# A change to a kernel

A Trainium2 kernel in raw Bass. Each change is traced through the code before it is run; then its result is given, and at the end why.

## The inputs

From the reference program:

~~~python
D_MODEL = 1024
BATCH = 1
SEQ = 256
DEPTH = 1
CHUNK = 64
RNN_WIDTH = 1024
RNN_BLOCKS = 16
RNN_BLOCK_DIM = RNN_WIDTH // RNN_BLOCKS
CONV_WIDTH = 4
LRU_C = 8.0
FOX_HEADS = 16
FOX_HEAD_DIM = 64
FOX_WIDTH = FOX_HEADS * FOX_HEAD_DIM
QUERY_BLOCK = 128
N_BRANCHES = 2
IN_COLS = 2 * RNN_WIDTH + 3 * FOX_WIDTH + FOX_HEADS + N_BRANCHES * D_MODEL
N_EXPERTS = 32
TOP_K = 4
D_FF = 1024
SWIGLU_LIMIT = 7.0
SWIGLU_ALPHA = 1.702
RMS_EPS = 1e-6
kernel_name = "hybrid_rglru_fox_moe_block"
_drawn_inputs = setup_inputs
def setup_inputs(seed: int = 0) -> dict:
    key = jax.random.key(seed)
    ks = jax.random.split(key, 24)
    f32 = jnp.float32
    nrm = lambda k, shape, scale: jax.random.normal(k, shape, f32) * scale
    u = jax.random.uniform(ks[9], (RNN_WIDTH,), f32, 0.9, 0.999)
    sig_l = u ** (1.0 / LRU_C)
    lru_lambda = jnp.log(sig_l) - jnp.log1p(-sig_l)
    return {
        "x": nrm(ks[0], (BATCH, SEQ, D_MODEL), 1.0),
        "g_mix": 1.0 + nrm(ks[1], (D_MODEL,), 0.02),
        "w_in": nrm(ks[2], (D_MODEL, IN_COLS), D_MODEL ** -0.5),
        "conv_w": nrm(ks[3], (CONV_WIDTH, RNN_WIDTH), CONV_WIDTH ** -0.5),
        "conv_b": nrm(ks[4], (RNN_WIDTH,), 0.01),
        "w_rg": nrm(ks[5], (RNN_BLOCKS, RNN_BLOCK_DIM, RNN_BLOCK_DIM), RNN_BLOCK_DIM ** -0.5),
        "b_rg": nrm(ks[6], (RNN_WIDTH,), 0.01),
        "w_ig": nrm(ks[7], (RNN_BLOCKS, RNN_BLOCK_DIM, RNN_BLOCK_DIM), RNN_BLOCK_DIM ** -0.5),
        "b_ig": nrm(ks[8], (RNN_WIDTH,), 0.01),
        "lru_lambda": lru_lambda,
        "b_f": 2.0 + nrm(ks[10], (FOX_HEADS,), 0.1),
        "w_lru_out": nrm(ks[11], (RNN_WIDTH, D_MODEL), RNN_WIDTH ** -0.5),
        "w_fox_out": nrm(ks[12], (FOX_WIDTH, D_MODEL), FOX_WIDTH ** -0.5),
        "w_o": nrm(ks[13], (D_MODEL, D_MODEL), D_MODEL ** -0.5),
        "g_ffn": 1.0 + nrm(ks[14], (D_MODEL,), 0.02),
        "w_router": nrm(ks[15], (D_MODEL, N_EXPERTS), D_MODEL ** -0.5),
        "b_router": nrm(ks[16], (N_EXPERTS,), 0.01),
        "w_gate_up": nrm(ks[17], (N_EXPERTS, D_MODEL, 2 * D_FF), D_MODEL ** -0.5),
        "b_gate_up": nrm(ks[18], (N_EXPERTS, 2 * D_FF), 0.01),
        "w_down": nrm(ks[19], (N_EXPERTS, D_FF, D_MODEL), D_FF ** -0.5),
        "b_down": nrm(ks[20], (N_EXPERTS, D_MODEL), 0.01),
        "g_final": 1.0 + nrm(ks[21], (D_MODEL,), 0.02),
    }
def setup_inputs(seed=0):
    import zlib
    import numpy as np
    out = dict(_drawn_inputs(seed))
    spreads = {}
    factors = {'b_rg': 26.616, 'b_ig': 25.74, 'b_gate_up': 8.0, 'b_down': 8.0, 'g_final': 20.972}
    for name, (base, spread) in spreads.items():
        noise = np.random.default_rng([zlib.crc32(name.encode()), seed]).standard_normal(out[name].shape)
        drawn = base * np.exp(spread * noise) if base else spread * noise
        out[name] = __import__('jax').numpy.asarray(drawn.astype(out[name].dtype))
    for name, factor in factors.items():
        out[name] = (out[name] * factor).astype(out[name].dtype)
    return out
~~~

## The kernel

This version passes the check below. Parts that the changes do not touch are left out, as marked.

~~~python
import math
from contextlib import ExitStack
import numpy as np
import concourse.bass as bass
from concourse import mybir
F32 = mybir.dt.float32
F32R = mybir.dt.float32r
I32 = mybir.dt.int32
ALU = mybir.AluOpType
ACT = mybir.ActivationFunctionType
AX = mybir.AxisListType
P = 128
S, D = 256, 1024
TT = S // P
KT = D // P
HEADS, HD = 16, 64
F_REST, F_ROWS = 96, 112
N_EXP, TOP_K, FF = 32, 4, 1024
# ... lines 19 to 24 left out
CC = 256
CHUNK = 2048
MIX_RING = 8
SLOTS = 64
ROUNDS = S // SLOTS
PAIRS = N_EXP // 2
GU_CHUNKS, DN_CHUNKS = KT, KT // 2
EXP_CHUNKS = GU_CHUNKS + DN_CHUNKS
ALL_CHUNKS = N_EXP * EXP_CHUNKS
C_LRU, C_K, C_Q, C_V, C_LG, C_GL, C_GF, C_WL, C_WF, C_WO = (4 * i for i in range(10))
MIX_CHUNKS = 40
W_IN_COL = {C_LRU: 0, C_K: 3072, C_Q: 2048, C_V: 4096, C_LG: 1024, C_GL: 5136, C_GF: 6160}
F_COL = 5120
assert MIX_CHUNKS % MIX_RING == 0
# ... lines 39 to 52 stand in the diff
def hybrid_block(nc, x, g_mix, w_in, conv_w, conv_b, w_rg, b_rg, w_ig, b_ig, lru_lambda, b_f,
                 w_lru_out, w_fox_out, w_o, g_ffn, w_router, b_router, w_gate_up, b_gate_up,
                 w_down, b_down, g_final, out):
    ctx = ExitStack()
    with ctx:
# ... lines 58 to 60 left out
            return ctx.enter_context(nc.psum_tensor(name, [P, 512], F32))
        def sem(name):
            return ctx.enter_context(nc.semaphore(name))
        def alias(name, shape, dt, at):
# ... lines 65 to 71 stand in the diff
            at = where[0]
            where[0] += n
            return at
# ... lines 75 to 96 stand in the diff
        y_lo = alias("y_lo", [P, KT, S], F32R, i_at)
        LG = alias("LG", [P, KT, S], F32, lg_at)
        Q = alias("Q", [P, KT, S], F32, q_at)
        K = alias("K", [P, KT, S], F32, k_at)
        V = alias("V", [P, TT, D], F32, v_at)
# ... lines 102 to 114 stand in the diff
        same_half = sb("same_half", [P, P])
        rows = sb("rows", [NVEC, P])
        vec = sb("vec", [P, NVEC + KT])
        wr_at = room("wr_room", 4 * KT * N_EXP)
        wr = alias("wr", [P, KT, N_EXP], F32, wr_at)
        neg8 = sb("neg8", [F_ROWS, HEADS])
        neg8_r = sb("neg8_r", [F_ROWS, HEADS], F32R)
# ... lines 122 to 124 left out
        bf = sb("bf", [F_ROWS, 1])
# ... lines 126 to 133 left out
        wf = flat(V)[:, 0:KT * F_ROWS].rearrange("p (k n) -> p k n", k=KT)
        fz = flat(LG)[0:F_ROWS, 0:2048].rearrange("p (n s) -> p n s", n=8)
        cumf = fz[:, 7, :]
        cumf_part = alias("cumf_part", [F_ROWS, S], F32R, lg_at + 5 * 4 * S)
        hT32 = I
        mult = flat(lru_pad)[:, 0:2048].rearrange("p (j s) -> p j s", j=KT)
        xs = flat(K).rearrange("p (t d) -> p t d", t=TT)
        a_sq = flat(GL)[:, 0:2048].rearrange("p (j s) -> p j s", j=KT)
        mg = XC
        tmp = GL[:, 0:2, :]
# ... lines 144 to 156 stand in the diff
        bgu_raw, bdn_raw = raw[:, 0:1024], raw[:, 1024:1536]
        bgu = alias("bgu", [P, 1024], F32R, probs_at)
# ... lines 159 to 166 stand in the diff
        actT = gate.rearrange("p (j h s) -> p j h s", h=2, s=SLOTS)
        actT_late = alias("actT_late", [P, 512], F32, bias_at)[:, :].rearrange("p (j h s) -> p j h s", h=2, s=SLOTS)
        Y = flat(x_sb)[:, 1536:2048]
# ... lines 170 to 172 left out
        selW = alias("selW", [P, TT, 2, P], F32, bias_at)
        onehot = alias("onehot", [P, 2, P], F32R, wr_at)
        EW = N_EXP + TOP_K
        lg, rep, top8, msk, expw = (sb(n, [P, TT, w]) for n, w in (("lg", EW), ("rep", EW), ("top8", 8), ("msk", N_EXP), ("expw", N_EXP)))
        tri, ones = (alias(n, [P, P], F32, at)[:, :] for n, at in (("tri", bias_at), ("ones", bias_at + 4 * P)))
# ... lines 178 to 180 left out
        g4 = alias("g4", [4, 2 * P], F32, lg_at)
        gain = vec[:, V_GFFN:V_GFFN + KT].rearrange("p (i m) -> p m i", i=2)
        nothing = stat[:, 68:69]
        pj = [bank("pj0"), bank("pj1")]
        acc_pair = [ctx.enter_context(nc.psum_tensor(n, [P, 1024], F32)) for n in ("s", "pt")]
        ps, (pt, po) = ([both[:, 0:512], both[:, 512:1024]] for both in acc_pair)
        ga, gb = bank("ga"), bank("gb")
        ob = [po, ga]
# ... lines 189 to 195 stand in the diff
        ident_ready, pick_ready, causal_ready, neg8_ready, iota_ready, f_zeroed, tri_ready, ones_ready, gatew_zeroed = (
            sem(n) for n in ("ident_ready", "pick_ready", "causal_ready", "neg8_ready", "iota_ready", "f_zeroed", "tri_ready", "ones_ready",
                             "gatew_zeroed"))
        gp_step, act_step, dve_step = sem("gp_step"), sem("act_step"), sem("dve_step")
        chunk_done = sem("chunk_done")
        hi_ready, lo_front_ready, lo_back_ready = sem("hi_ready"), sem("lo_front_ready"), sem("lo_back_ready")
        act_evac, dve_evac = sem("act_evac"), sem("dve_evac")
        hT32_ready, hT_hi_ready, hT_lo_ready = sem("hT32_ready"), sem("hT_hi_ready"), sem("hT_lo_ready")
        y_hi_ready, y_lo_ready, o_hi_ready, o_lo_ready, m_hi_ready, m_lo_ready = (
            sem(n) for n in ("y_hi_ready", "y_lo_ready", "o_hi_ready", "o_lo_ready", "m_hi_ready", "m_lo_ready"))
        eps_ready, sumsq_ready, rms_ready, xs_ready, vec_psum, vec_ready, hT_psum, wr_ready = (
# ... lines 207 to 212 stand in the diff
        lam_abs, lam_exp, gelu_ready, gl_ready, gf_ready, ylru_ready, scans_done, merged_ready = (
            sem(n) for n in ("lam_abs", "lam_exp", "gelu_ready", "gl_ready", "gf_ready", "ylru_ready", "scans_done", "merged_ready"))
        f_psum, f_exp, cum_ready, s_psum, logits_ready, exp_ready, p_ready, pt_psum, pt_ready, o_psum, o_evac = (
            sem(n) for n in ("f_psum", "f_exp", "cum_ready", "s_psum", "logits_ready", "exp_ready", "p_ready", "pt_psum",
                             "pt_ready", "o_psum", "o_evac"))
        sumsq2, sumsq2_ready, rms2, rs2_ready, bgu_part_ready, bgu_split, rest_row_ready, h2T_psum, h2T_ready, router_psum, neg_top, exp_top, mask_ready, pos_psum = (
            sem(n) for n in ("sumsq2", "sumsq2_ready", "rms2", "rs2_ready", "bgu_part_ready", "bgu_split", "rest_row_ready", "h2T_psum", "h2T_ready", "router_psum", "neg_top",
                             "exp_top", "mask_ready", "pos_psum"))
        comb_ready, maxp_ready, maxT_psum, flag_ready = (
            sem(n) for n in ("comb_ready", "maxp_ready", "maxT_psum", "flag_ready"))
        sel_ready, selw_ready, onehot_ready, gathered, hga_ready, hgb_ready, gate_ready, up_ready, sig_ready, glu_ready, act_ready = (
            sem(n) for n in ("sel_ready", "selw_ready", "onehot_ready", "gathered", "hga_ready", "hgb_ready", "gate_ready",
                             "up_ready", "sig_ready", "glu_ready", "act_ready"))
        selw_transposed, selwt_ready, act_transposed, actT_ready, y_ready, scattered = (
            sem(n) for n in ("selw_transposed", "selwt_ready", "act_transposed", "actT_ready", "y_ready",
# ... lines 228 to 240 left out
        def _(sp):
            for t in range(TT):
                sp.dma_start(x_sb[:, t, :], x[0, t * P:(t + 1) * P, :]).then_inc(x_loaded[t], 16)
            def piece_src(e, m):
                if m < GU_CHUNKS // 2:
                    return w_gate_up[bass.ds(e, 1), 2 * m * P:2 * (m + 1) * P, :].rearrange("e (p i) n -> p (e i n)", i=2)
                j = m - GU_CHUNKS // 2
                return w_down[bass.ds(e, 1), 4 * j * P:4 * (j + 1) * P, :].rearrange("e (p i) n -> p (e i n)", i=4)
            def chunk_src(e, c):
                return piece_src(e, c // 2)[:, c % 2 * CHUNK:(c % 2 + 1) * CHUNK]
            def mix_split(c):
# ... lines 252 to 275 stand in the diff
                    for r0 in (0, F_REST):
                        sp.dma_start(wf[:, :, r0:r0 + HEADS], w_in[:, F_COL:F_COL + HEADS].rearrange("(k p) n -> p k n", p=P)).then_inc(small_loaded, 16)
                        sp.dma_start(bf[r0:r0 + HEADS, :], b_f.rearrange("(h a) -> h a", a=1)).then_inc(small_loaded, 16)
                    sp.dma_start(wr[:, :, :].rearrange("p (m i) n -> p m (i n)", i=2),
# ... lines 280 to 286 stand in the diff
                sp.dma_start(mix[c % MIX_RING].rearrange("p (k n) -> p k n", k=KT),
                             mixer_chunk_src(c)).then_inc(mix_loaded[c % MIX_RING], 16)
                if c == 7:
                    sp.wait_ge(gatew_zeroed, 1)
                    for w, bd in ((w_rg, wrg_bd), (w_ig, wig_bd)):
# ... lines 292 to 306 stand in the diff
            with sp.If(over > 0):
                sp.wait_ge(chunk_done, MIX_CHUNKS + ALL_CHUNKS)
                with sp.Fori(1, ROUNDS) as r:
# ... lines 310 to 316 stand in the diff
                    sp.wait_ge(final_ready, 2 * t + h + 1)
                    sp.dma_start(out[0, t * P:(t + 1) * P, h * 512:(h + 1) * 512],
                                 yo[:, t, h * 512:(h + 1) * 512]).then_inc(out_stored, 16)
            sp.wait_ge(out_stored, 16 * TT * 2)
        @block.gpsimd
        def _(g):
            steps = [0]
            def link(ins):
                steps[0] += 1
                ins.then_inc(gp_step, 1)
                g.wait_ge(gp_step, steps[0])
# ... lines 328 to 367 left out
        def _(act):
            steps = [0]
            def link(ins):
                steps[0] += 1
                ins.then_inc(act_step, 1)
                act.wait_ge(act_step, steps[0])
# ... lines 374 to 401 left out
            def after_chunk(c):
                if c + 2 < MIX_CHUNKS:
                    split(c + 2)
                if c < C_WL:
                    evac(c)
            def first_tap(c):
                act.wait_ge(pad_ready, 1)
                act.wait_ge(act_evac, c + 1)
                for j in (2 * c, 2 * c + 1):
                    act.activation(XC[:, j, :], lru_pad[:, j, 0:S], ACT.Identity, scale=vec[:, V_CONVW + j:V_CONVW + j + 1],
                                   bias=vec[:, V_CONVB + j:V_CONVB + j + 1]).then_inc(tap_ready, 1)
            split(0)
            act.wait_ge(vec_ready, 1)
            for b in range(4):
                act.wait_ge(hT_psum, b + 1)
                for j in (2 * b, 2 * b + 1):
                    ins = act.activation(hT_hi[:, j, :], xT_bank[b][:, j % 2 * S:(j % 2 + 1) * S], ACT.Identity,
                                         scale=vec[:, V_GMIX + j:V_GMIX + j + 1])
# ... lines 420 to 426 left out
            for j in range(KT):
                act.activation(hT32[:, j, :], xT_bank[j // 2][:, j % 2 * S:(j % 2 + 1) * S], ACT.Identity,
                               scale=vec[:, V_GMIX + j:V_GMIX + j + 1]).then_inc(hT32_ready, 1)
# ... lines 430 to 435 left out
            link(act.activation(fz[:, 0, :], ga[0:F_ROWS, 0:S], ACT.Identity, bias=bf[:, 0:1]))
            link(act.activation(fz[:, 1, :], fz[:, 0, :], ACT.Abs))
            act.activation(fz[:, 2, :], fz[:, 1, :], ACT.Exp, scale=-1.0).then_inc(f_exp, 1)
            act.wait_ge(lam_abs, 1)
            act.activation(lam[:, 1, :], lam[:, 0, :], ACT.Exp, scale=-1.0).then_inc(lam_exp, 1)
            for j in range(KT):
                after_chunk(C_K + j)
                act.wait_ge(gates_psum, j + 1)
                b = (ga, gb)[j % 2]
                act.activation(R[:, j, :], b[:, 0:S], ACT.Sigmoid, bias=vec[:, V_BRG + j:V_BRG + j + 1]).then_inc(ri_ready, 1)
# ... lines 446 to 457 stand in the diff
                        n = 2 * (s % 2) + q
                        act.activation(L[:, s % 2, lo:hi], L[:, s % 2, lo:hi], ACT.Exp, scale=1 / math.sqrt(HD),
                                       bias=stat[:, 8 + n:9 + n], accum_out=stat[:, 12 + n:13 + n]).then_inc(exp_ready, 1)
                if s % 2 == 0 and s >= 4:
# ... lines 462 to 468 stand in the diff
                    act.wait_ge(act_evac, C_LG + 4)
                    act.activation(LG[:, :, :], LG[:, :, :], ACT.Gelu_apprx_tanh).then_inc(gelu_ready, 1)
                if s == 10:
                    act.wait_ge(ylru_ready, 1)
                    act.wait_ge(scans_done, 1)
                    act.activation(y_hi[:, :, :], XC[:, :, :], ACT.Identity).then_inc(y_hi_ready, 1)
# ... lines 475 to 477 left out
                if s == 16:
                    act.wait_ge(act_evac, C_GF + 4)
                    act.activation(GF[:, :, :], GF[:, :, :], ACT.Sigmoid).then_inc(gf_ready, 1)
                    act.wait_ge(o_evac, 6)
                    act.activation(hT_hi[:, 0:6, :], Q[:, 0:6, :], ACT.Identity).then_inc(o_hi_ready, 1)
            act.wait_ge(o_psum, HEADS)
            act.activation(Q[:, KT - 1, :], ob[1][:, 0:S], ACT.Identity).then_inc(o_evac, 1)
            act.wait_ge(o_evac, KT)
            act.activation(hT_hi[:, 6:8, :], Q[:, 6:8, :], ACT.Identity).then_inc(o_hi_ready, 1)
# ... lines 487 to 498 stand in the diff
                    split(C_WO + c + 2)
                act.wait_ge(dve_evac, C_WO - C_WL + c + 1)
                for t in range(TT):
# ... lines 502 to 505 left out
                if c == 2:
                    act.wait_ge(late_loaded, 128)
                    act.wait_ge(rest_row_ready, 4)
                    act.activation(bgu_part[:, :], bgu_raw, ACT.Identity, scale=rest_row[:, 0:1]).then_inc(bgu_part_ready, 1)
                    act.activation(bdn_part[:, :], bdn_raw, ACT.Identity, scale=rest_row[:, 0:1]).then_inc(bgu_part_ready, 1)
# ... lines 511 to 525 left out
            def hg_copy(p):
                act.wait_ge(gathered, p * 2 + 1)
                for k in range(KT // 2):
                    ins = act.activation(hg[:, k, :, :], ga[:, k * P:(k + 1) * P].rearrange("p (i s) -> p i s", i=2), ACT.Identity,
                                         scale=gain[:, k // 2, k % 2:k % 2 + 1])
# ... lines 531 to 587 left out
        def _(dve):
            v = nc.vector
            steps = [0]
            def link(ins):
                steps[0] += 1
                ins.then_inc(dve_step, 1)
                dve.wait_ge(dve_step, steps[0])
# ... lines 595 to 612 left out
            def split_lower(c):
                dve.wait_ge(hi_ready, c + 1)
                src = mix[c % MIX_RING].rearrange("p (k n) -> p k n", k=KT)
                for half, ready in ((slice(0, KT // 2), lo_front_ready), (slice(KT // 2, KT), lo_back_ready)):
                    v.tensor_tensor(w_lo[c % 2][:, half, :], src[:, half, :], w_hi[c % 2][:, half, :].bitcast(F32),
                                    ALU.subtract).then_inc(ready, 1)
# ... lines 619 to 682 left out
            v.tensor_tensor(wr_rows, wr_rows, gain.unsqueeze(3).broadcast_to([P, KT // 2, 2, N_EXP]), ALU.mult).then_inc(wr_ready, 1)
            split_lower(10)
            half_log1p_end(fz[:, 3, :], fz[:, 4, :], fz[:, 5, :])
            split_lower(11)
            link(v.tensor_scalar(fz[:, 3, :], fz[:, 0, :], 0.0, None, ALU.min))
            link(v.scalar_tensor_tensor(fz[:, 4, :], fz[:, 5, :], -2.0, fz[:, 3, :], ALU.mult, ALU.add))
            link(v.memset(fz[:, 6, :], 1.0))
            link(v.tensor_tensor_scan(cumf, fz[:, 6, :], fz[:, 4, :], 0.0, ALU.mult, ALU.add))
# ... lines 691 to 697 stand in the diff
            decay(6)
            split_lower(13)
            decay(7)
            dve.wait_ge(cum_ready, 1)
            def merge_lru(c):
                dve.wait_ge(gl_ready, 1)
                dve.wait_ge(chunk_done, C_WL + c + 1)
                v.tensor_tensor(mg[:, 2 * c:2 * c + 2, :], pj[c % 2][:, :].rearrange("p (a s) -> p a s", a=2),
                                GL[:, 2 * c:2 * c + 2, :], ALU.mult).then_inc(dve_evac, 1)
            for s in range(HEADS + 2):
# ... lines 708 to 719 left out
                if s < HEADS:
# ... lines 721 to 723 left out
                    link(v.tensor_tensor(L[:, s % 2, :], ps[s % 2][:, 0:3 * P], causal[:, :], ALU.add))
                    n = 2 * (s % 2)
                    link(v.reduce_max(stat[:, 24:25], L[:, s % 2, 0:P], AX.X))
                    link(v.reduce_max(stat[:, 25:26], L[:, s % 2, P:3 * P], AX.X))
                    v.tensor_scalar(stat[:, 8 + n:10 + n], stat[:, 24:26], -1.0 / math.sqrt(HD), None,
                                    ALU.mult).then_inc(logits_ready, 1)
# ... lines 730 to 752 stand in the diff
                    dve.wait_ge(gelu_ready, 1)
                    v.tensor_tensor(XC[:, :, :], XC[:, :, :], LG[:, :, :], ALU.mult).then_inc(ylru_ready, 1)
                if s == 11:
                    dve.wait_ge(ylru_ready, 1)
                    dve.wait_ge(y_hi_ready, 1)
                    v.tensor_tensor(y_lo[:, :, :], XC[:, :, :], y_hi[:, :, :].bitcast(F32), ALU.subtract).then_inc(y_lo_ready, 1)
# ... lines 759 to 761 left out
            split_lower(31)
            merge_lru(1)
            dve.wait_ge(o_hi_ready, 2)
            v.tensor_tensor(hT_lo[:, 6:8, :], Q[:, 6:8, :], hT_hi[:, 6:8, :].bitcast(F32), ALU.subtract).then_inc(o_lo_ready, 1)
# ... lines 766 to 772 stand in the diff
                                GF[:, 2 * c:2 * c + 2, :], ALU.mult).then_inc(dve_evac, 1)
# ... lines 774 to 784 stand in the diff
                if C_WO + c + 2 < MIX_CHUNKS:
                    split_lower(C_WO + c + 2)
                dve.wait_ge(chunk_done, C_WO + c + 1)
                v.tensor_tensor(as_read(x2[:, :, c * CC:(c + 1) * CC]), x_sb[:, :, c * CC:(c + 1) * CC].rearrange("q t (n i) -> q t n i", i=2),
                                pj[c % 2][:, :].rearrange("q (t n i) -> q t n i", t=TT, i=2), ALU.add).then_inc(dve_evac, 1)
# ... lines 790 to 792 left out
            v.tensor_reduce(stat[:, 20:22], stat[:, 48:56].rearrange("p (t c) -> p t c", t=TT), AX.X, ALU.add).then_inc(sumsq2_ready, 1)
# ... lines 794 to 926 left out
        def _(pe):
            mm = nc.tensor.matmul
# ... lines 929 to 935 left out
            for j in range(KT):
                for t in range(TT):
                    if j == 0:
                        pe.wait_ge(xs_ready, t + 1)
                    c0 = S * (j % 2) + t * P
                    last = nc.tensor.transpose((ps[0], ps[1], pt, po)[j // 2][:, c0:c0 + P], xs[:, t, j * P:(j + 1) * P], ident[:, :])
                if j % 2:
                    last.then_inc(hT_psum, 1)
            def free_pj(c):
                if c - 2 >= C_WL:
                    pe.wait_ge(dve_evac, c - 1 - C_WL)
                elif c >= 2:
                    pe.wait_ge(act_evac, c - 1)
            def chunk(c):
                g = c // 4 * 4
                b = c % 2
                a_hi, a_lo = (y_hi, y_lo) if g in (C_WL, C_WO) else (hT_hi, hT_lo)
                pe.wait_ge(hi_ready, c + 1)
                pe.wait_ge(lo_front_ready, c + 1)
                free_pj(c)
                for a in range(2):
# ... lines 957 to 972 stand in the diff
                for n, (w, x_) in enumerate(((w_hi, hT_hi), (w_lo, hT_hi), (w_hi, hT_lo))):
                    for a in range(2):
                        for k in range(KT):
# ... lines 976 to 983 left out
                            last = mm((pj[0], gb)[a][:, 0:S], w[0][:, k, a * P:(a + 1) * P], x_[:, k, :],
                                      start=(n == 0 and k == 0), stop=(n == 2 and k == KT - 1))
                last.then_inc(chunk_done, 1)
# ... lines 987 to 992 left out
            for k in range(KT):
                last = mm(ga[0:F_ROWS, 0:S], wf[:, k, :], hT32[:, k, :], start=(k == 0), stop=(k == KT - 1))
            last.then_inc(f_psum, 1)
            for j in range(KT):
# ... lines 997 to 1004 left out
                b = (ga, gb)[j % 2]
                mm(b[:, 0:S], wrg_bd[:, j, :], XC[:, j, :], start=True, stop=True)
                mm(b[:, S:2 * S], wig_bd[:, j, :], XC[:, j, :], start=True, stop=True).then_inc(gates_psum, 1)
            for s in range(HEADS + 2):
                if s < HEADS and s % 2 == 0:
                    if s == 0:
                        pe.wait_ge(cum_ready, 1)
                    if s % 4 == 0:
                        pe.wait_ge(act_evac, C_Q + s // 4 + 1)
# ... lines 1014 to 1027 stand in the diff
                    pe.wait_ge(y_hi_ready, 1)
                    pe.wait_ge(y_lo_ready, 1)
                chunk(C_V + s)
                if 1 <= s <= HEADS:
# ... lines 1032 to 1034 left out
                    for b in range(3):
                        last = nc.tensor.transpose(pt[:, b * P:(b + 1) * P], L[:, (s - 1) % 2, b * P:(b + 1) * P], ident[:, :])
                    last.then_inc(pt_psum, 1)
                if s >= 3 and s % 2:
# ... lines 1039 to 1046 left out
                    for q, t, start in ((0, 0, True), (1, 0, True), (1, 1, False)):
                        for i in range(2):
                            last = mm(ob[j % 2][HD * i:HD * (i + 1), q * P:(q + 1) * P],
# ... lines 1050 to 1116 left out
            def gate_up(i, chunk_at, pair=None):
                for b in range(2):
                    mm(pj[b][:, :], onehot[:, i, :], bgu[:, b * 512:(b + 1) * 512], start=True, stop=False)
                for c in range(GU_CHUNKS):
# ... lines 1121 to 1123 left out
                    for q in range(4):
                        h = SLOTS * (q % 2)
                        last = mm(pj[q // 2][h:h + SLOTS, :], hg[:, c, i, :], w[:, q * 512:(q + 1) * 512],
                                  start=False, stop=(c == GU_CHUNKS - 1))
                    last.then_inc(chunk_done, 1)
            def transpose_selW():
                for i in range(2):
                    for t in range(TT):
                        last = nc.tensor.transpose(pj[1][:, (i * TT + t) * P:(i * TT + t + 1) * P], selW[:, t, i, :], ident[:, :])
                last.then_inc(selw_transposed, 1)
            def transpose_act():
                for j in range(4):
                    last = nc.tensor.transpose(pj[0][:, j * P:(j + 1) * P],
                                               up.rearrange("p (r i) -> p i r", i=4)[:, j, :], ident[:, :])
                last.then_inc(act_transposed, 1)
            def down(i, chunk_at, actT=actT):
                mm(gb[:, :], onehot[:, i, :], bdn[:, :], start=True, stop=False)
                for c in range(DN_CHUNKS):
                    w = chunk_at(GU_CHUNKS + c)
                    for a in range(2):
                        f = 2 * c + a
                        for q in range(2):
                            h = SLOTS * q
                            last = mm(gb[h:h + SLOTS, :], actT[:, f % 4, f // 4, :],
                                      w[:, a * D + q * 512:a * D + (q + 1) * 512], start=False, stop=(f == KT - 1))
                    last.then_inc(chunk_done, 1)
            def scatter(i, t, first=False):
                for q in range(2):
                    h = SLOTS * q
                    last = mm(acc[t][q][:, :], selWT[h:h + SLOTS, i, t * P:(t + 1) * P], Y[h:h + SLOTS, :],
                              start=first, stop=True, skip_group_check=True)
                last.then_inc(scattered, 1)
            pe.wait_ge(sel_ready, 1)
            gather_half(0)
# ... lines 1158 to 1166 stand in the diff
                    return chunk_of(n, c)
                if i == 0:
                    pe.wait_ge(hga_ready, p + 1)
# ... lines 1170 to 1218 left out
            with pe.If(over > 0):
                with pe.Fori(1, ROUNDS) as r:
                    with pe.Fori(0, PAIRS) as p:
                        pair = r * PAIRS + p
                        pe.wait_ge(sel_ready, pair + 1)
                        gather_half(0)
                        gather_half(1)
                        pe.wait_ge(hga_ready, pair + 1)
                        pe.wait_ge(hgb_ready, pair + 1)
                        pe.wait_ge(onehot_ready, pair + 1)
# ... lines 1229 to 1236 stand in the diff
                                pe.wait_ge(selw_ready, pair + 1)
                                transpose_selW()
                            transpose_act()
                            pe.wait_ge(actT_ready, n + 1)
                            pe.wait_ge(selwt_ready, pair + 1)
# ... lines 1242 to 1246 left out
_INS = ["x", "g_mix", "w_in", "conv_w", "conv_b", "w_rg", "b_rg", "w_ig", "b_ig", "lru_lambda", "b_f", "w_lru_out",
        "w_fox_out", "w_o", "g_ffn", "w_router", "b_router", "w_gate_up", "b_gate_up", "w_down", "b_down", "g_final"]
def kernel(**inputs):
# ... lines 1250 to 1253 left out
    for name in _INS:
        a = np.ascontiguousarray(inputs[name])
        arrays[f"in_{name}"] = a
        args.append(nc.dram_tensor(f"in_{name}", a.shape, mybir.dt.from_np(a.dtype), kind="ExternalInput").ap())
# ... lines 1258 to 1261 left out
~~~

## The check

Each version is built for the chip and then run in the instruction-level simulator with its race detector on. The run must end, and the outputs must be finite and agree with the reference within bounds. A version can fail by a data race, a semaphore race, a deadlock, NaN or inf, wrong values, a read of memory that it has not written, or a refusal by the build. The simulator fills memory that was never written with NaN and refuses most reads of bytes that still belong to an earlier tile.

## Change 1, to the kernel above

~~~diff
--- before.py
+++ after.py
@@ -39,14 +39,31 @@
 ORDER = [(e, c) for e in range(N_EXP - 2) for c in range(EXP_CHUNKS)]
 ORDER += [(e, c) for lo, hi in ((0, GU_CHUNKS), (GU_CHUNKS, EXP_CHUNKS)) for e in (N_EXP - 2, N_EXP - 1) for c in range(lo, hi)]
 PLACE = {ec: q for q, ec in enumerate(ORDER)}
-N_SLOTS = 23
 SCRATCH = 1024
-SLOT_OF = [q % N_SLOTS for q in range(ALL_CHUNKS)]
-USER_BEFORE, USES, LAST_USER = [], [], {}
-for _q, _s in enumerate(SLOT_OF):
-    USER_BEFORE.append(LAST_USER.get(_s))
-    USES.append(SLOT_OF[:_q + 1].count(_s))
-    LAST_USER[_s] = _q
+N_PLACES = 23
+PAIR_AT = [1, 3, 5, 7, 9, 21, 19, 11, 13, 15, 17]
+QUAD_AT = [7, 19, 11, 15, 1]
+FIRST = [0] + [p + i for p in PAIR_AT for i in range(2)]
+QUAD_FROM, QUAD_TO = EXP_CHUNKS * 8, EXP_CHUNKS * (N_EXP - 2)
+def plan():
+    loads = [(h, 1, p) for h, p in enumerate(FIRST)] + [(N_PLACES, 1, 0)]
+    for turn, h in enumerate(range(N_PLACES + 1, QUAD_FROM, 2)):
+        loads.append((h, 2, PAIR_AT[turn % len(PAIR_AT)]))
+    for turn, h in enumerate(range(QUAD_FROM, ALL_CHUNKS, 4)):
+        p = QUAD_AT[turn % len(QUAD_AT)]
+        loads += [(h, 4, p)] if h < QUAD_TO else [(h, 2, p), (h + 2, 2, p + 2)]
+    h, _, p = loads.pop()
+    return loads + [(h, 1, p), (h + 1, 1, p + 1)]
+LOADS = plan()
+AFTER, COUNT, LOAD_OF, PLACE_OF, TOTAL = [], [], {}, {}, [0] * N_PLACES
+_last = {}
+for _i, (_h, _n, _p) in enumerate(LOADS):
+    AFTER.append(max((_last.get(_p + _m, -1) for _m in range(_n))))
+    TOTAL[_p] += 1
+    COUNT.append(TOTAL[_p])
+    for _m in range(_n):
+        _last[_p + _m] = _h + _m
+        LOAD_OF[_h + _m], PLACE_OF[_h + _m] = _i, _p + _m
 EARLY = {20: 0, 24: 1, 32: 2, 36: 3}
 NVEC = 72
 V_GMIX, V_CONVW, V_CONVB, V_BRG, V_BIG, V_LAM, V_GFFN = 0, 8, 40, 48, 56, 64, 72
@@ -65,7 +82,7 @@
             return nc.alloc_sbuf_tensor_at(name, shape, dt, offset=at)
         BUF = 4 * CHUNK
         PADDED = 4 * KT * (S + CONV - 1)
-        slab_bytes = 24 * BUF + PADDED
+        slab_bytes = 25 * BUF + PADDED
         sb("slab", [P, slab_bytes // 4])
         where = [nc.sbuf_base - slab_bytes]
         def take(n=BUF):
@@ -75,22 +92,23 @@
         def room(name, n):
             sb(name, [P, n // 4])
             return nc.sbuf_base - n
-        mix_at = [take() for _ in range(MIX_RING)]
+        in_order = ["spare", "spare2", "lg", "k", "v", "q", "mix0", "mix1", "mix2", "mix3", "mix4", "xc", "mix7",
+                    "whi0", "wlo0", "r", "i", "whi1", "wlo1", "mix5", "mix6", "hl", "lp"]
+        place_at = [take(PADDED if n == "lp" else BUF) for n in in_order]
+        at = dict(zip(in_order, place_at))
+        mix_at = [at[f"mix{i}"] for i in range(MIX_RING)]
         mix = [alias(f"mix{i}", [P, CHUNK], F32, at) for i, at in enumerate(mix_at)]
-        whi_at, wlo_at = zip(*((take(), take()) for _ in range(2)))
+        whi_at, wlo_at = ([at[f"{n}{i}"] for i in range(2)] for n in ("whi", "wlo"))
         w_hi = [alias(f"w_hi{i}", [P, KT, CC], F32R, at) for i, at in enumerate(whi_at)]
         w_lo = [alias(f"w_lo{i}", [P, KT, CC], F32R, at) for i, at in enumerate(wlo_at)]
-        k_at, lg_at = take(), take()
-        q_at, v_at = take(), take()
-        hl_at, xc_at = take(), take()
-        lp_at, spare_at = take(PADDED), take()
+        k_at, lg_at, q_at, v_at, hl_at, xc_at, lp_at = (at[n] for n in ("k", "lg", "q", "v", "hl", "xc", "lp"))
         hh_at, x_at = take(), take()
         x_sb = alias("x_sb", [P, TT, D], F32, x_at)
         hT_hi = alias("hT_hi", [P, KT, S], F32R, hh_at)
         hT_lo = alias("hT_lo", [P, KT, S], F32R, hl_at)
         lru_pad = alias("lru_pad", [P, KT, S + CONV - 1], F32, lp_at)
         XC = alias("XC", [P, KT, S], F32, xc_at)
-        r_at, i_at = take(), take()
+        r_at, i_at = at["r"], at["i"]
         R = alias("R", [P, KT, S], F32, r_at)
         I = alias("I", [P, KT, S], F32, i_at)
         y_hi = alias("y_hi", [P, KT, S], F32R, r_at)
@@ -102,13 +120,12 @@
         gl_at = take()
         GL = alias("GL", [P, KT, S], F32, gl_at)
         GF = alias("GF", [P, KT, S], F32, lp_at)
-        spare2_at = room("spare2", BUF)
         probs_at = room("probs", 2 * 4 * 2 * 3 * P)
         L = alias("L", [P, 2, 3 * P], F32, probs_at)
         PT = alias("PT", [P, 2, 3 * P], F32, probs_at + 4 * 2 * 3 * P)
-        bias_at = room("bias", 4 * 3 * P + 4 * S)
+        bias_at = room("bias", 2 * 4 * 3 * P)
         causal = alias("causal", [P, 3 * P], F32, bias_at)
-        cumf_r = alias("cumf_r", [F_ROWS, S], F32R, bias_at + 4 * 3 * P)
+        cumf_r = alias("cumf_r", [F_ROWS, 3 * P], F32R, bias_at + 4 * 3 * P)
         ident = sb("ident", [P, P])
         pick = sb("pick", [P, N_EXP + 2])
         rest_row = sb("rest_row", [P, 1])
@@ -144,13 +161,14 @@
         x2 = alias("x2", [P, TT, D], F32, hh_at)
         def as_read(t):
             return t.rearrange("q t (i n) -> q t n i", i=2)
-        slot_at = [spare_at, spare2_at, lg_at, k_at, v_at, q_at, *mix_at[0:5], hl_at, lp_at, mix_at[5], mix_at[6], xc_at, mix_at[7],
-                   whi_at[0], wlo_at[0], r_at, i_at, whi_at[1], wlo_at[1]]
-        assert len(slot_at) == N_SLOTS
-        slot = [alias(f"slot{i}", [P, CHUNK], F32, at) for i, at in enumerate(slot_at)]
-        END_SLOT = ALL_CHUNKS % N_SLOTS
-        assert END_SLOT >= EXP_CHUNKS
-        yo = slot[END_SLOT + 1].rearrange("p (t d) -> p t d", t=TT)
+        assert [place_at[p] for p in FIRST] == [at[n] for n in (
+            "spare", "spare2", "lg", "k", "v", "q", "mix0", "mix1", "mix2", "mix3", "mix4", "hl", "lp", "mix5", "mix6", "xc",
+            "mix7", "whi0", "wlo0", "r", "i", "whi1", "wlo1")]
+        slot = [alias(f"slot{i}", [P, CHUNK], F32, p) for i, p in enumerate(place_at)]
+        pairs = {i: alias(f"pair{i}", [P, 2 * CHUNK], F32, place_at[i]) for i in sorted({p for _, n, p in LOADS if n == 2})}
+        quads = {i: alias(f"quad{i}", [P, 4 * CHUNK], F32, place_at[i]) for i in QUAD_AT}
+        spill = 7
+        yo = slot[5].rearrange("p (t d) -> p t d", t=TT)
         def h2T_at(k):
             return x_sb[:, k % 2, k // 2 * S:(k // 2 + 1) * S]
         raw = alias("raw", [P, 1536], F32, probs_at)
@@ -159,8 +177,8 @@
         bdn = alias("bdn", [P, 512], F32R, probs_at + 4 * 1024)
         bgu_part = alias("bgu_part", [P, 1024], F32R, gl_at + 4 * 1024)
         bdn_part = alias("bdn_part", [P, 512], F32R, gl_at + 4 * 512)
-        gfin_b = slot[END_SLOT][:, 0:D]
-        junk = [slot[END_SLOT][:, D:2 * D], yo[:, 1, :]]
+        gfin_b = slot[0][:, 0:D]
+        junk = [slot[0][:, D:2 * D], yo[:, 1, :]]
         gate = flat(x_sb)[:, 0:512]
         sig = flat(x_sb)[:, 512:1024]
         up = flat(x_sb)[:, 1024:1536]
@@ -189,7 +207,7 @@
         xT_bank = [ps[0], ps[1], pt, po]
         acc = [[ps[0], ps[1]], [pt, po]]
         mix_loaded = [sem(f"mix{i}_loaded") for i in range(MIX_RING)]
-        loaded = [sem(f"slot{i}_loaded") for i in range(N_SLOTS)]
+        loaded = [sem(f"slot{i}_loaded") for i in range(N_PLACES)]
         x_loaded = [sem(f"x{t}_loaded") for t in range(TT)]
         rows_loaded, gatew_loaded, small_loaded, late_loaded, gfin_loaded = (
             sem(n) for n in ("rows_loaded", "gatew_loaded", "small_loaded", "late_loaded", "gfin_loaded"))
@@ -207,6 +225,7 @@
             sem(n) for n in ("eps_ready", "sumsq_ready", "rms_ready", "xs_ready", "vec_psum", "vec_ready", "hT_psum",
                              "wr_ready"))
         tap_ready = sem("tap_ready")
+        wf_half = sem("wf_half")
         pad_ready, conv_even, conv_ready, gates_psum, ri_ready, loga_ready, tanh_ready, a_ready, mult2_ready, mult_ready = (
             sem(n) for n in ("pad_ready", "conv_even", "conv_ready", "gates_psum", "ri_ready", "loga_ready", "tanh_ready", "a_ready",
                              "mult2_ready", "mult_ready"))
@@ -252,24 +271,32 @@
                 sp.wait_ge(lo_front_ready, c + 1)
                 sp.wait_ge(lo_back_ready, c + 1)
             free_after = {mix_at[i]: (lambda c=MIX_CHUNKS - MIX_RING + i: mix_split(c)) for i in range(MIX_RING)}
-            free_after[spare_at] = free_after[spare2_at] = lambda: None
+            free_after[at["spare"]] = free_after[at["spare2"]] = lambda: None
             free_after[lg_at] = lambda: sp.wait_ge(ylru_ready, 1)
             free_after[k_at] = lambda: sp.wait_ge(s_psum, HEADS)
             free_after[v_at] = lambda: sp.wait_ge(o_psum, HEADS)
             free_after[q_at] = lambda: (sp.wait_ge(o_hi_ready, 2), sp.wait_ge(o_lo_ready, 2))
             free_after[hl_at] = lambda: sp.wait_ge(chunk_done, C_WF + 4)
-            free_after[lp_at] = lambda: sp.wait_ge(merged_ready, 4)
-            free_after[xc_at] = lambda: (sp.wait_ge(m_hi_ready, 4), sp.wait_ge(m_lo_ready, 4))
+            free_after[lp_at] = lambda: sp.wait_ge(merged_ready, 5)
+            free_after[xc_at] = lambda: (sp.wait_ge(m_hi_ready, 5), sp.wait_ge(m_lo_ready, 5))
             free_after[whi_at[0]] = free_after[wlo_at[0]] = lambda: sp.wait_ge(chunk_done, MIX_CHUNKS - 1)
-            for at in (r_at, i_at, whi_at[1], wlo_at[1]):
-                free_after[at] = lambda: sp.wait_ge(chunk_done, MIX_CHUNKS)
-            def load_expert_chunk(q):
-                s = SLOT_OF[q]
-                if USER_BEFORE[q] is None:
-                    free_after[slot_at[s]]()
+            for last_used in (r_at, i_at, whi_at[1], wlo_at[1]):
+                free_after[last_used] = lambda: sp.wait_ge(chunk_done, MIX_CHUNKS)
+            def load_expert(load):
+                h, n, p = LOADS[load]
+                e, c = ORDER[h]
+                if AFTER[load] < 0:
+                    free_after[place_at[p]]()
                 else:
-                    sp.wait_ge(chunk_done, MIX_CHUNKS + USER_BEFORE[q] + 1)
-                sp.dma_start(slot[s][:, :], chunk_src(*ORDER[q])).then_inc(loaded[s], 16)
+                    sp.wait_ge(chunk_done, MIX_CHUNKS + AFTER[load] + 1)
+                if n == 1:
+                    sp.dma_start(slot[p][:, :], chunk_src(e, c)).then_inc(loaded[p], 16)
+                elif n == 2:
+                    sp.dma_start(pairs[p][:, :], piece_src(e, c // 2)).then_inc(loaded[p], 16)
+                else:
+                    src = w_gate_up[bass.ds(e, 1), c * P:(c + 4) * P, :] if c < GU_CHUNKS else w_down[bass.ds(e, 1), :, :]
+                    sp.dma_start(quads[p][:, :].rearrange("p (m x) -> p m x", m=2),
+                                 src.rearrange("e (m p i) n -> p (e m) (i n)", m=2, p=P)).then_inc(loaded[p], 16)
             for c in range(MIX_CHUNKS):
                 if c == 4:
                     sp.wait_ge(f_zeroed, 2)
@@ -280,7 +307,7 @@
                                  w_router.rearrange("(m p i) n -> p m (i n)", p=P, i=2)).then_inc(small_loaded, 16)
                     sp.dma_start(brt[:, :], b_router.rearrange("(a n) -> a n", a=1).broadcast_to([P, N_EXP])).then_inc(small_loaded, 16)
                 if c in EARLY:
-                    load_expert_chunk(EARLY[c])
+                    load_expert(EARLY[c])
                 if c >= MIX_RING:
                     sp.wait_ge(lo_front_ready, c - MIX_RING + 1)
                     sp.wait_ge(lo_back_ready, c - MIX_RING + 1)
@@ -292,15 +319,15 @@
                         heads = w.rearrange("(j two) i o -> two i j o", two=2)
                         for h in range(2):
                             sp.dma_start(bd[HD * h:HD * h + HD, :, HD * h:HD * h + HD], heads[h]).then_inc(gatew_loaded, 16)
-            load_expert_chunk(len(EARLY))
+            load_expert(len(EARLY))
             for i in range(4):
                 sp.dma_start(bgu_raw[i * N_EXP:(i + 1) * N_EXP, :].rearrange("e (q n) -> e q n", q=2),
                              b_gate_up.rearrange("e (q h n) -> h e q n", q=2, h=2)[i // 2]).then_inc(late_loaded, 16)
             for i in range(4):
                 sp.dma_start(bdn_raw[i * N_EXP:(i + 1) * N_EXP, :], b_down[:, i // 2 * 512:(i // 2 + 1) * 512]).then_inc(late_loaded, 16)
-            for q in range(len(EARLY) + 1, ALL_CHUNKS):
-                load_expert_chunk(q)
-            sp.wait_ge(chunk_done, MIX_CHUNKS + LAST_USER[END_SLOT] + 1)
+            for load in range(len(EARLY) + 1, len(LOADS)):
+                load_expert(load)
+            sp.wait_ge(chunk_done, MIX_CHUNKS + N_PLACES + 1)
             sp.dma_start(gfin_b, g_final.rearrange("(a n) -> a n", a=1).broadcast_to([P, D])).then_inc(gfin_loaded, 16)
             sp.wait_ge(flag_ready, 1)
             over = sp.value_load(flag_i[0:1, 0:1], min_val=0, max_val=1)
@@ -310,7 +337,7 @@
                     with sp.Fori(0, N_EXP) as e:
                         for c in range(EXP_CHUNKS):
                             sp.wait_ge(chunk_done, r * ALL_CHUNKS + e * EXP_CHUNKS + (MIX_CHUNKS + c - EXP_CHUNKS + 1))
-                            sp.dma_start(slot[c][:, :], chunk_src(e, c)).then_inc(loaded[c], 16)
+                            sp.dma_start(slot[spill + c][:, :], chunk_src(e, c)).then_inc(loaded[spill + c], 16)
             sp.end_ifs()
             for t in range(TT):
                 for h in range(2):
@@ -446,12 +473,14 @@
                 act.activation(I[:, j, :], b[:, S:2 * S], ACT.Sigmoid, bias=vec[:, V_BIG + j:V_BIG + j + 1]).then_inc(ri_ready, 1)
             act.wait_ge(loga_ready, KT)
             act.activation(mult, R[:, :, :], ACT.Tanh).then_inc(tanh_ready, 1)
-            act.activation(a_sq, R[:, :, :], ACT.Exp, scale=2.0).then_inc(tanh_ready, 1)
-            act.wait_ge(tanh_ready, 2)
-            act.activation(R[:, :, :], R[:, :, :], ACT.Exp).then_inc(a_ready, 1)
             for s in range(HEADS + 2):
                 if s >= 1:
                     after_chunk(C_V - 1 + s)
+                if s == 1:
+                    act.activation(a_sq, R[:, :, :], ACT.Exp, scale=2.0).then_inc(tanh_ready, 1)
+                if s == 2:
+                    act.wait_ge(tanh_ready, 2)
+                    act.activation(R[:, :, :], R[:, :, :], ACT.Exp).then_inc(a_ready, 1)
                 if s < HEADS:
                     act.wait_ge(logits_ready, s + 1)
                     for q, (lo, hi) in enumerate(((0, P), (P, 3 * P))):
@@ -462,7 +491,7 @@
                     j = s // 2 - 2
                     act.wait_ge(o_psum, 2 * j + 2)
                     act.activation(Q[:, j, :], ob[j % 2][:, 0:S], ACT.Identity).then_inc(o_evac, 1)
-                if s == 2:
+                if s == 3:
                     act.wait_ge(mult2_ready, 1)
                     act.activation(mult, mult, ACT.Sqrt, scale=-1.0).then_inc(mult_ready, 1)
                 if s == 8:
@@ -487,12 +516,14 @@
             for c in range(C_V + HEADS + 1, C_WF):
                 after_chunk(c)
             act.wait_ge(y_lo_ready, 1)
-            for j in range(4):
-                if j < 3:
-                    after_chunk(C_WF + j)
+            for j in range(3):
+                after_chunk(C_WF + j)
                 act.wait_ge(chunk_done, C_WF + j + 1)
                 act.wait_ge(merged_ready, j + 1)
                 act.activation(y_hi[:, 2 * j:2 * j + 2, :], mg[:, 2 * j:2 * j + 2, :], ACT.Identity).then_inc(m_hi_ready, 1)
+            for j in (KT - 2, KT - 1):
+                act.wait_ge(merged_ready, j - 2)
+                act.activation(y_hi[:, j, :], mg[:, j, :], ACT.Identity).then_inc(m_hi_ready, 1)
             after_chunk(C_WF + 3)
             for c in range(4):
                 if C_WO + c + 2 < MIX_CHUNKS:
@@ -691,7 +722,8 @@
             link(v.tensor_scalar(cumf_part[:, :], cumf, rest_row[0:F_ROWS, 0:1], None, ALU.mult))
             dve.wait_ge(neg8_ready, 1)
             link(v.tensor_copy(neg8_r[:, :], neg8[:, :]))
-            v.tensor_tensor(cumf_r[:, :], cumf, cumf_part[:, :].bitcast(F32), ALU.subtract).then_inc(cum_ready, 1)
+            link(v.tensor_tensor(cumf_r[:, P:], cumf, cumf_part[:, :].bitcast(F32), ALU.subtract))
+            v.tensor_tensor(cumf_r[:, 0:P], cumf[:, 0:P], cumf_part[:, 0:P].bitcast(F32), ALU.subtract).then_inc(cum_ready, 1)
             for j in range(6):
                 decay(j)
             split_lower(12)
@@ -730,23 +762,23 @@
                     dve.wait_ge(logits_ready, s + 1)
                 if s >= 1:
                     split_lower(C_V + 1 + s)
-                if s == 0:
+                if s == 1:
                     dve.wait_ge(tanh_ready, 2)
                     v.scalar_tensor_tensor(mult, a_sq, 1.0, mult, ALU.add, ALU.mult).then_inc(mult2_ready, 1)
-                if s == 1:
+                if s == 2:
                     dve.wait_ge(ri_ready, 2 * KT)
                     dve.wait_ge(conv_ready, KT)
                     link(v.tensor_tensor(I[:, :, :], I[:, :, :], XC[:, :, :], ALU.mult))
-                if s == 3:
+                if s == 4:
                     dve.wait_ge(mult_ready, 1)
                     link(v.tensor_tensor(I[:, :, :], I[:, :, :], mult, ALU.mult))
-                if 4 <= s <= 7:
+                if 5 <= s <= 8:
                     dve.wait_ge(a_ready, 1)
-                    for j in (2 * s - 8, 2 * s - 7):
+                    for j in (2 * s - 10, 2 * s - 9):
                         ins = v.tensor_tensor_scan(XC[:, j, :], R[:, j, :], I[:, j, :], 0.0, ALU.mult, ALU.add)
                         if j < KT - 1:
                             link(ins)
-                    if s == 7:
+                    if s == 8:
                         ins.then_inc(scans_done, 1)
                 if s == 9:
                     dve.wait_ge(scans_done, 1)
@@ -766,7 +798,7 @@
             for c in range(2, 4):
                 split_lower(C_WL + c + 2)
                 merge_lru(c)
-            for c in range(4):
+            for c in range(3):
                 dve.wait_ge(gf_ready, 1)
                 dve.wait_ge(chunk_done, C_WF + c + 1)
                 v.tensor_tensor(tmp, pj[c % 2][:, :].rearrange("p (a s) -> p a s", a=2),
@@ -774,11 +806,22 @@
                 dve.wait_ge(dve_evac, 4 + c + 1)
                 v.tensor_tensor(mg[:, 2 * c:2 * c + 2, :], mg[:, 2 * c:2 * c + 2, :], tmp, ALU.add).then_inc(merged_ready, 1)
                 dve.wait_ge(merged_ready, c + 1)
-                if c < 3:
-                    split_lower(C_WF + c + 2)
+                split_lower(C_WF + c + 2)
                 dve.wait_ge(m_hi_ready, c + 1)
                 v.tensor_tensor(y_lo[:, 2 * c:2 * c + 2, :], mg[:, 2 * c:2 * c + 2, :],
                                 y_hi[:, 2 * c:2 * c + 2, :].bitcast(F32), ALU.subtract).then_inc(m_lo_ready, 1)
+            for j in (KT - 2, KT - 1):
+                if j == KT - 2:
+                    dve.wait_ge(wf_half, 1)
+                    link(v.tensor_tensor(tmp[:, 0, :], pj[1][:, 0:S], GF[:, j, :], ALU.mult))
+                else:
+                    dve.wait_ge(chunk_done, C_WF + 4)
+                    v.tensor_tensor(tmp[:, 1, :], gb[:, 0:S], GF[:, j, :], ALU.mult).then_inc(dve_evac, 1)
+                    dve.wait_ge(dve_evac, 8)
+                v.tensor_tensor(mg[:, j, :], mg[:, j, :], tmp[:, j % 2, :], ALU.add).then_inc(merged_ready, 1)
+                dve.wait_ge(merged_ready, j - 2)
+                dve.wait_ge(m_hi_ready, j - 2)
+                v.tensor_tensor(y_lo[:, j, :], mg[:, j, :], y_hi[:, j, :].bitcast(F32), ALU.subtract).then_inc(m_lo_ready, 1)
             split_lower(C_WO + 1)
             link(v.memset(lg[:, :, 0:TOP_K], BIG))
             for c in range(4):
@@ -957,16 +1000,18 @@
                     for k in range(KT):
                         if a == 0 and k == KT // 2:
                             pe.wait_ge(lo_back_ready, c + 1)
-                        if c == C_WO and a == 0 and k % 2 == 0:
-                            pe.wait_ge(m_hi_ready, k // 2 + 1)
-                            pe.wait_ge(m_lo_ready, k // 2 + 1)
+                        if c == C_WO and a == 0 and (k % 2 == 0 or k == KT - 1):
+                            pe.wait_ge(m_hi_ready, k // 2 + 1 + k // (KT - 1))
+                            pe.wait_ge(m_lo_ready, k // 2 + 1 + k // (KT - 1))
                         for n, (w, x_) in enumerate(((w_hi, a_hi), (w_hi, a_lo), (w_lo, a_hi))):
                             if g in (C_V, C_WO):
                                 lhs, rhs = x_[:, k, a * P:(a + 1) * P], w[b][:, k, :]
                             else:
                                 lhs, rhs = w[b][:, k, a * P:(a + 1) * P], x_[:, k, :]
-                            last = mm(pj[b][:, a * S:(a + 1) * S], lhs, rhs, start=(k == 0 and n == 0),
-                                      stop=(k == KT - 1 and n == 2))
+                            to = gb[:, 0:S] if c == C_WF + 3 and a else pj[b][:, a * S:(a + 1) * S]
+                            last = mm(to, lhs, rhs, start=(k == 0 and n == 0), stop=(k == KT - 1 and n == 2))
+                    if c == C_WF + 3 and a == 0:
+                        last.then_inc(wf_half, 1)
                 last.then_inc(chunk_done, 1)
             def first_chunk():
                 pe.wait_ge(hi_ready, 1)
@@ -1014,14 +1059,14 @@
                     if s >= 2:
                         pe.wait_ge(logits_ready, s)
                     j = s // 2
+                    for h in range(2):
+                        mm(ps[h][:, 0:3 * P], neg8_r[:, s + h:s + h + 1].broadcast_to([F_ROWS, P]), cumf_r[:, :],
+                           start=True, stop=False)
                     for q, (c0, n) in enumerate(((0, P), (P, 2 * P))):
                         for h in range(2):
                             r0 = HD * h
-                            mm(ps[h][:, c0:c0 + n], Q[r0:r0 + HD, j, q * P:(q + 1) * P], K[r0:r0 + HD, j, 0:n],
-                               start=True, stop=False)
-                        for h in range(2):
-                            last = mm(ps[h][:, c0:c0 + n], neg8_r[:, s + h:s + h + 1].broadcast_to([F_ROWS, P]), cumf_r[:, 0:n],
-                                      start=False, stop=True)
+                            last = mm(ps[h][:, c0:c0 + n], Q[r0:r0 + HD, j, q * P:(q + 1) * P], K[r0:r0 + HD, j, 0:n],
+                                      start=False, stop=(q == 1))
                             if q == 1:
                                 last.then_inc(s_psum, 1)
                 if C_V + s == C_WL:
@@ -1158,9 +1203,11 @@
             gather_half(1)
             pe.wait_ge(bgu_split, 1)
             def chunk_of(n, c):
-                q = PLACE[n, c]
-                pe.wait_ge(loaded[SLOT_OF[q]], 16 * USES[q])
-                return slot[SLOT_OF[q]][:, :]
+                h = PLACE[n, c]
+                load = LOAD_OF[h]
+                if h == LOADS[load][0]:
+                    pe.wait_ge(loaded[PLACE_OF[h]], 16 * COUNT[load])
+                return slot[PLACE_OF[h]][:, :]
             for n in range(N_EXP - 1):
                 p, i = divmod(n, 2)
                 def chunk_at(c):
@@ -1229,8 +1276,8 @@
                         for i in range(2):
                             n = r * N_EXP + p * 2 + i
                             def chunk_at(c):
-                                pe.wait_ge(loaded[c], n * 16 + 16 * (SLOT_OF.count(c) - N_EXP + 1))
-                                return slot[c][:, :]
+                                pe.wait_ge(loaded[spill + c], n * 16 + 16 * (TOTAL[spill + c] - N_EXP + 1))
+                                return slot[spill + c][:, :]
                             gate_up(i, chunk_at)
                             pe.wait_ge(act_ready, n + 1)
                             if i == 0:
~~~

### Trace

1. Hunks in order.
- Plan: `LOADS`, `AFTER`, `COUNT`, `TOTAL` replace `SLOT_OF`; loads of 1, 2 or 4 chunks.
- Slab 24 to 25 `BUF`; `spare2` moves into it; 23 places in a fixed order.
- `bias` room widens; `cumf_r` becomes `[F_ROWS, 384]`.
- New aliases `pairs`, `quads`; `spill = 7`; `yo = slot[5]`; `gfin_b`, `junk[0]` in `slot[0]`.
- New semaphore `wf_half`.
- SP: `merged_ready`, `m_hi_ready`, `m_lo_ready` waits go 4 to 5; `load_expert`; new `gfin` wait; overflow slots shifted.
- ACT: `a_sq` and Exp of `R` move to s=1, 2; Sqrt to s=3; last `y_hi` split in two.
- DVE: two `cumf_r` writes; LRU steps one s later; last merge split over `pj[1]` and `gb`.
- PE: chunk 35, a=1 goes to `gb`; score group reordered; `chunk_of` and overflow waits.

2. Space. Old slab takes: 8+4+2+2+2+2+2+2+1 = 25, one PADDED, so 24 `BUF`. New: 23 places plus `hh`, `x`, `gl` = 26, one PADDED, so 25 `BUF`. `spare2` room is removed, net zero. `bias` goes from 2560 to 3072 bytes. The total cannot be formed from the printed lines.

3. Layout. Places: 0 spare, 1 spare2, 2 lg, 3 k, 4 v, 5 q, 6-10 mix0-4, 11 xc, 12 mix7, 13 whi0, 14 wlo0, 15 r, 16 i, 17 whi1, 18 wlo1, 19 mix5, 20 mix6, 21 hl, 22 lp. `FIRST` = 0,1..10,21,22,19,20,11..18, matching the assert list name by name. PADDED is last, so places are contiguous; pair 21 ends inside lp, and quad 19 covers 19-22.

4. Plan by hand. Loads h=0..22 are singles with `AFTER` -1, so `free_after` is needed for one place only. h=23 goes to place 0, `AFTER` 0. Pairs run h=24..94, 36 turns; turn 0 on places 1,2 has `AFTER` 2 and waits `chunk_done >= 43`. Even h with 12 chunks per expert gives even c, so `c // 2` names a whole piece. Turns 33-35 (h=90, 92, 94) use 1, 3, 5. Quads start at h=96 on 7-10, last held by turns 25, 26 (h=74..77), `AFTER` 77. Quad at 1 (h=112) covers 1-4, `AFTER` 93. `QUAD_TO` = 360; turn 66 has 66%5=1, so p = 19, 11, 15, 1, 7, 19 for h=360..380. Pairs land on 19,21,11,13,15,17,1,3,7,9,19 and the last splits into singles on 21, 22. In `ORDER` the tail is gu30, gu31, dn30, dn31, all with even c at even h. Does a load wait on a chunk not yet loaded? `AFTER` is always an earlier h already issued, so no cycle forms, given PE consumes in `ORDER`; the tail lines 1170-1218 are left out.

5. Quad source. For gate_up rows `c*128..(c+4)*128` split as m=2, p=128, i=2: row = c*128+256m+2p+i, equal to `piece_src(e, c//2+m)`. For down, 1024 rows give i=4, row = 512m+4p+i, equal to pieces 4 and 5. Each half is 4096 elements, two chunks. Partitions stay in dim 0 of the destination.

6. Load semaphores. One DMA per load increments `loaded[p]`, `COUNT` counts per start place, and PE waits at the first chunk of the load; later chunks follow in PE order. Can two DMAs share `loaded[p]` in flight? The next load starting at p waits `chunk_done` past the last user of p, which followed PE's wait, so increments are ordered.

7. End buffers. Place 0 is last used by h=23; the `gfin` wait is 40+23+1 = 64, matching. `yo` on place 5 holds h=94 last and place 6 h=95; quads and tail touch neither. Overflow uses 7..18, clear of 0 and 5. For r=1, n=32: wait 512+16*(TOTAL-31) = 16*(TOTAL+1), correct; even places such as 8 have TOTAL 1 and give 32. First overflow loads follow `chunk_done >= 40+384`.

8. `cumf_r`. Columns 128:384 take all 256 values, 0:128 the first 128, matching the score layout (0,128),(128,256). The first write is linked, so `cum_ready` covers both. `cumf_part` was linked. `selW` (2048 B) and `actT_late` fit as before.

9. Score group. Each `ps[h]` gets one `start=True` matmul over 0:384, then two accumulating matmuls on 0:128 and 128:384. The Trainium skill, "PSUM — Partial Sum Buffer", states that the first matmul clears the bank's bits and sets those it writes, and later ones add where set; M=128 covers all quadrants, so both add. 384 fits one bank. `s_psum` still rises twice per pair, h=0 then h=1, each on that bank's last write. Row tiles: K=64 matmuls at rows 0 and 64 write different banks; into one bank the 112-row matmul and the 64-row one share rows for either h. The waits on `cum_ready`, `act_evac`, `logits_ready` still precede the first write.

10. ACT/DVE reorder: cycle? ACT s=1 issues `a_sq` after `after_chunk(12)` and before `logits_ready >= 2`. DVE s=1 issues logits(1), `split_lower(14)`, then waits `tanh_ready >= 2`. `split(14)` is in `after_chunk(12)`; `evac(12)` needs chunk 12, which needs only earlier work, the earlier lowers among it. No cycle, subject to lines 708-723, left out. `tanh_ready` increments both come from ACT in order. The in-place Exp waits for 2. Sqrt at s=3 waits `mult2_ready`, given at DVE s=1.

11. Aliases under the delay. `a_sq` lies in GL, first evacuated at chunk 20 (ACT s=9); its DVE read precedes `mult2_ready`, waited at s=3. `mult` lies under GF, evacuated at chunk 24 (s=13); DVE reads it at s=4, linked, before `ylru_ready`, waited by ACT at s=10. Scans at s=5..8 cover j=0..7; `scans_done` fires at s=8, waited at s=9 and s=10.

12. Merge counts. `merged_ready`: 3 then 4, 5; j-2 gives 4, 5. `m_hi_ready`, `m_lo_ready` likewise; PE k=6 waits 4, k=7 waits 3+1+1 = 5. `dve_evac`: 4, 5-7, then 8 at j=7. `free_pj(37)` waits 36-28 = 8, after the linked `pj[1]` read. ACT's removed wait `chunk_done >= 36` is implied by `merged_ready >= 5`, but ACT already needs only `mg`; `y_hi` readers ended at chunk 31. `tmp[:,0]` rewrite follows `merged_ready >= 3`; `tmp[:,1]` too. `wf_half` sits on a different matmul from `chunk_done`.

13. The new `gb` write. DVE reads `pj[1]` while PE writes `gb`, separate banks. Earlier reader of `gb`: ACT sigmoids for j=7, last `ri_ready`; DVE waits `ri_ready >= 16` at s=2, and chunk 35 waits `lo_front_ready >= 36` from later DVE work, so the order holds. `ob` is `po`, `ga`. The read of `gb` waits `chunk_done >= 36`. Later PE writes of `gb` come after chunk 37's `dve_evac >= 8`; router lines are left out. `split_lower(37)` follows as before; `split(37)` in `after_chunk(35)` comes after `m_hi_ready` 5, which DVE also needs first.

14. Weighing. No printed line shows a fault. The riskiest new access is the quad load over places last filled by two different pairs, closed by `sp.wait_ge(chunk_done, MIX_CHUNKS + AFTER[load] + 1)` with the maximum over its places; next is the `gb` write, closed by `dve.wait_ge(chunk_done, C_WF + 4)`. Remaining risk lies in the 512 added bytes and the builder's handling of the new aliases. The forecast is a pass.

Verdict before the run: it passes the check (chance of passing: 80 in 100).

### Result

The version read memory that it had not written, or went out of bounds.

~~~text
RuntimeError: Attempt to read data for sbuf tensor slot1_84 (id: 61) accessed memory that's potentially conflicting with
  - pair1_106 (line 82, 
~~~

## Trying a fix

The message, cut after "(line 82, ", says that a read through `slot1` met bytes that belong to `pair1`. `plan()` places h=24 and 25 with one load on places 1 and 2. `load_expert` writes that load through `pairs[p][:, :]`, over the bytes that `slot[1]` and `slot[2]` held for h=1 and 2. PE waits correctly on `loaded[1]`, but the new line `return slot[PLACE_OF[h]][:, :]` hands it `slot[1]`, a different tensor over those bytes, so the check refuses the read. Quads have the same mismatch from h=96. A repair must read every chunk through the tensor its load wrote, at its offset in the load. `chunk_of` is the place: writing through single slots would undo the joined transfers. The overflow path already writes and reads `slot[spill + c]`.

~~~diff
--- before.py
+++ after.py
@@ -1206,7 +1206,9 @@
                 h = PLACE[n, c]
                 load = LOAD_OF[h]
-                if h == LOADS[load][0]:
-                    pe.wait_ge(loaded[PLACE_OF[h]], 16 * COUNT[load])
-                return slot[PLACE_OF[h]][:, :]
+                first, width, place = LOADS[load]
+                if h == first:
+                    pe.wait_ge(loaded[place], 16 * COUNT[load])
+                tensor = {1: slot, 2: pairs, 4: quads}[width][place]
+                return tensor[:, (h - first) * CHUNK:(h - first + 1) * CHUNK]
             for n in range(N_EXP - 1):
                 p, i = divmod(n, 2)
~~~

Singles, pairs and quads are now each read through the tensor that their load filled, with offsets of 0 to 3 times `CHUNK`. Addresses, semaphore counts and space stay the same, and the final singles on 21 and 22 still use `slot`. The left-out tail likely fetches through `chunk_of`. The remaining risk is a fault hidden behind this one, in the later quad loads, the end buffers or the values; the counts recounted for those agree, so a pass is likely. Chance of passing: 86 in 100.

The patched version passed the check.

The run confirms that the read fault is gone and that no other fault fails the check; the patched version was not run on a chip. The patch only quiets the check: TensorE reads the same addresses after the same waits, so it gives up no overlap and no part of the change. No other printed place needs mending. That the left-out tail fetches through `chunk_of` was a guess in the forecast, labelled likely.

## Why change 1 failed

The deciding rule comes from the message and the check's description: the simulator refuses most reads of bytes that belong to another tile, this one among them. Before the change, each expert chunk was both loaded and read as `slot[s]`, which protected the equivalent `return`.

Only the checker objects. The read at h=24 follows `loaded[1] >= 32`, with one DMA in flight on that semaphore. The Trainium skill, "DMA: Bandwidth & Descriptors", states that the full increment means all data has landed.

The trace in hindsight. Step 1 listed the new `pairs` and `quads` aliases, but no step asked under which name their bytes are read. Step 6 visited `chunk_of` and closed on ordering alone: "PE waits at the first chunk of the load; later chunks follow in PE order". It assumed that an ordered access to the right address satisfies the check. Setting `sp.dma_start(pairs[p][:, :], ...)` beside `return slot[PLACE_OF[h]][:, :]`, for the pair load that step 4 had already placed, would have shown two names.

Step 14 wrongly said "No printed line shows a fault". It also left "the builder's handling of the new aliases" as residual risk, whereas the refusal came from the simulator's read check. The place and turn counts of step 4 hold, and the patched version keeps them.

To carry over. When a change adds an alias over existing SBUF buffers and writes through it, check that every later read goes through the tensor that last wrote those bytes, or through a view of that tensor. Matching addresses and a correct semaphore wait do not satisfy the simulator's ownership check.
